# A change to a kernel

A Trainium2 kernel in raw Bass. Each change is traced through the code before it is run; then its result is given, and at the end why.

## The inputs

From the reference program:

~~~python
D_MODEL = 1024
BATCH = 1
SEQ = 256
DEPTH = 2
CHUNK = 64
SB_BLOCK = 128
EPS = 1e-6
GLA_HEADS = 4
GLA_HEAD_K = 64
GLA_HEAD_V = 128
GLA_DK = GLA_HEADS * GLA_HEAD_K
GLA_DV = GLA_HEADS * GLA_HEAD_V
GLA_GATE_RANK = 16
GLA_GATE_NORMALIZER = 16.0
SB_HEADS = 8
SB_HEAD_DIM = 64
SB_D = SB_HEADS * SB_HEAD_DIM
MIX_WIDTH = GLA_DV + SB_D
IN_WIDTH = 2 * GLA_DK + 2 * GLA_DV + GLA_GATE_RANK + 3 * SB_D
CONV_WIDTH = 31
D_FF = -(-8 * D_MODEL // (3 * 256)) * 256
N_EVEN = (DEPTH + 1) // 2
N_ODD = DEPTH // 2
DEPTH_2 = 1
RET_HEADS = 4
RET_QK_DIM = 256
RET_V_DIM = 256
RET_QK = RET_HEADS * RET_QK_DIM
RET_V = RET_HEADS * RET_V_DIM
POOL_WINDOWS = (2, 4, 8, 16)
POOL_GROUPS = 4
POOL_GROUP_DIM = 256
POOL_WIDTH = POOL_GROUPS * POOL_GROUP_DIM
N_BRANCH = 2
IN_WIDTH_2 = 2 * RET_QK + 2 * RET_V + POOL_WIDTH + N_BRANCH * D_MODEL
D_FF_2 = 2816
ROPE_BASE = 10000.0
NORM_EPS = 1e-6
FFN_RES_WEIGHT = 0.5
_drawn_inputs = setup_inputs
def setup_inputs(seed=0):
    out = dict(first_inputs(seed))
    for name, value in second_inputs(seed + 1).items():
        if name != "x":
            out[name + "_2"] = value
    return out
def setup_inputs(seed=0):
    import zlib
    import numpy as np
    out = dict(_drawn_inputs(seed))
    spreads = {}
    factors = {'hy_sb_q_norm': 4.607,
     'hy_sb_k_norm': 5.044,
     'cv_b_pw1': 5.343,
     'cv_ln_b': 5.667,
     'cv_b_pw2': 3.514,
     'norm_ffn1_2': 8.0,
     'norm_mix_2': 5.706,
     'gate_bias_2': 8.0,
     'pool_scale_2': 25.351,
     'norm_ffn2_2': 29.088,
     'norm_final_2': 8.269}
    for name, (base, spread) in spreads.items():
        noise = np.random.default_rng([zlib.crc32(name.encode()), seed]).standard_normal(out[name].shape)
        drawn = base * np.exp(spread * noise) if base else spread * noise
        out[name] = __import__('jax').numpy.asarray(drawn.astype(out[name].dtype))
    for name, factor in factors.items():
        out[name] = (out[name] * factor).astype(out[name].dtype)
    return out
~~~

## The kernel

This version passes the check below. Parts that the changes do not touch are left out, as marked.

~~~python
from contextlib import ExitStack
import concourse.bass as bass
from concourse import mybir
P = 128
D = 1024
T = 256
FC = 11
UC = 2048
R = 4
S = 4
F32 = mybir.dt.float32
F32R = mybir.dt.float32r
ALU = mybir.AluOpType
ACT = mybir.ActivationFunctionType
AXX = mybir.AxisListType.X
EPS = 1e-6
NK = {"ident": 0, "later": 128, "ones": 256, "mask": 384, "rest": 640, "blk": 768}
NKW = 770
PAR = {"mix0": 0, "ffn0": 8, "mix1": 16, "ffn1": 24, "n1": 32, "nm": 40, "n2": 48, "gla": 56, "gq": 57, "gk": 58,
       "b_dw": 59, "ln_g": 67, "ln_b": 75, "pool": 83, "w_dw": 91}
PARW = 91 + 8 * 31
UNITS = {"sq": 2, "sk": 2, "sv": 2, "gqk": 2, "gv": 2, "gr": 2, "hout": 4, "ff0": 33, "pw1": 8, "pw2": 4, "ff1": 33,
         "ffa": 33, "p": 4, "pw": 1, "gp": 8, "q": 4, "k": 4, "v": 4, "gret": 4, "gu": 8, "out2": 4, "ffb": 33}
def build(nc, xin, wst, wg, wg2, cst, par, brow, cosin, rmask, pmat, out):
    NU = wst.shape[0]
    assert NU == sum(UNITS.values())
    with ExitStack() as ctx:
        def sb(name, shape, dt=F32):
            return ctx.enter_context(nc.sbuf_tensor(name, shape, dt))
        class Engine:
            def __init__(self, name):
                self.name, self.items, self.count, self.seen = name, [], 0, {}
                self.sem = ctx.enter_context(nc.semaphore("done_" + name))
            def wait(self, *tokens):
                for tok in tokens:
                    if tok is None:
                        continue
                    if isinstance(tok, list):
                        self.wait(*tok)
                        continue
                    sem, value = tok
                    if self.seen.get(sem.name, 0) < value:
                        self.seen[sem.name] = value
                        self.items.append(lambda e, sem=sem, value=value: e.wait_ge(sem, value))
            def do(self, fn, *tokens, inc=True):
                self.wait(*tokens)
                if not inc:
                    self.items.append(fn)
                    return None
                self.count += 1
                self.items.append(lambda e: fn(e).then_inc(self.sem, 1))
                return self.sem, self.count
        pe, act, dve, pool, sp = Engine("pe"), Engine("act"), Engine("dve"), Engine("pool"), Engine("sp")
        raw = sb("raw", [P, R, UC])
        whi = sb("whi", [P, S, UC], F32R)
        wlo = sb("wlo", [P, S, UC], F32R)
        xh = sb("xh", [P, 8, T], F32R)
        xl = sb("xl", [P, 8, T], F32R)
        yh = sb("yh", [P, 8, T], F32R)
        yl = sb("yl", [P, 8, T], F32R)
        h = sb("h", [P, 2, D])
        kc = sb("kc", [P, NKW])
        pr = sb("pr", [P, PARW])
        st = sb("st", [P, 96])
        sil = sb("sil", [P, 2, T])
        hid = sb("hid", [P, 2, T])
        AR = sb("AR", [P, 14080])
        ps = [ctx.enter_context(nc.psum_tensor(f"ps{i}", [P, 512], F32)) for i in range(8)]
        free = [None] * 8
        def const(name, n=P):
            return kc[:, NK[name]:NK[name] + n]
        def parm(name, k=0, n=1):
            return pr[:, PAR[name] + k:PAR[name] + k + n]
        ident = const("ident")
        slot_sem = [ctx.enter_context(nc.semaphore(f"raw{i}")) for i in range(R)]
        def load(dst, src, *tokens):
            sem = ctx.enter_context(nc.semaphore(f"load{len(sp.items)}"))
            sp.wait(*tokens)
            sp.items.append(lambda e: e.dma_start(dst, src).then_inc(sem, 16))
            return sem, 16
        hi_done, lo_done, unit_done = {}, {}, {}
        loaded = [0]
        split = [0]
        def load_unit():
            v = loaded[0]
            if v < NU and (v < R or v - R in lo_done):
                sp.wait(lo_done.get(v - R))
                sem = slot_sem[v % R]
                sp.items.append(lambda e: e.dma_start(raw[:, v % R, :], wst[v]).then_inc(sem, 16))
                loaded[0] += 1
                return True
            return False
        def pump(most=S):
            while True:
                while load_unit():
                    pass
                most -= 1
                v = split[0]
                if most < 0 or v >= NU or v >= loaded[0] or not (v < S or v - S in unit_done):
                    return
                split[0] += 1
                arrived = (slot_sem[v % R], 16 * (v // R + 1))
                hi_done[v] = act.do(lambda e, v=v: e.copy(whi[:, v % S, :], raw[:, v % R, :]),
                                    arrived, unit_done.get(v - S))
                lo_done[v] = (pool if v in on_pool else dve).do(lambda e, v=v: e.tensor_tensor(wlo[:, v % S, :], raw[:, v % R, :],
                                                                   whi[:, v % S, :].bitcast(F32), ALU.subtract),
                                    hi_done[v], unit_done.get(v - S))
        first = UNITS["sq"] + UNITS["sk"] + UNITS["sv"] + UNITS["gqk"] + UNITS["gv"] + UNITS["gr"] + UNITS["hout"]
        first += UNITS["ff0"]
        on_pool = (first + 3, first + 5, first + 7, first + 9, first + 11)
        at = [0]
        plan, here = {}, [0]
        def later(n, fn):
            plan.setdefault(here[0] + n, []).append(fn)
        def gap():
            for fn in plan.pop(here[0], []):
                fn()
            here[0] += 1
        def gaps_left():
            while plan:
                gap()
        def take(n, ahead=True):
            pump(S if ahead else 1)
            us = list(range(at[0], at[0] + n))
            at[0] += n
            for u in us:
                assert u in lo_done
            return us
        def mm3(o, ah, al, bh, bl, start, stop, skip=False, inc=False):
            pe.do(lambda e: e.matmul(o, ah, bh, start=start, stop=False, skip_group_check=skip), inc=False)
            pe.do(lambda e: e.matmul(o, ah, bl, start=False, stop=False, skip_group_check=skip), inc=False)
            return pe.do(lambda e: e.matmul(o, al, bh, start=False, stop=stop, skip_group_check=skip), inc=inc)
        def mm(o, a, b, start=True, stop=True, skip=False, inc=True, deps=()):
            return pe.do(lambda e: e.matmul(o, a, b, start=start, stop=stop, skip_group_check=skip), *deps, inc=inc)
        def tr(o, i, deps=(), inc=True):
            return pe.do(lambda e: e.transpose(o, i, ident[0:i.shape[0], 0:i.shape[0]]), *deps, inc=inc)
        def A(out_, in_, func, *deps, scale=1.0, bias=0.0, accum=None):
            return act.do(lambda e: e.activation(out_, in_, func, bias=bias, scale=scale, accum_out=accum)
                          if accum is not None else e.activation(out_, in_, func, bias=bias, scale=scale), *deps)
        def tables(name):
            act.do(lambda e: e.preload_act_table_set(name), inc=False)
        def TT(out_, a, b, op, *deps, eng=dve):
            return eng.do(lambda e: e.tensor_tensor(out_, a, b, op), *deps)
        def TS(out_, a, s1, s2, op0, op1, *deps, eng=dve):
            if op1 is None:
                return eng.do(lambda e: e.tensor_scalar(out_, a, s1, None, op0), *deps)
            return eng.do(lambda e: e.tensor_scalar(out_, a, s1, s2, op0, op1), *deps)
        def STT(out_, a, s, b, op0, op1, *deps):
            return dve.do(lambda e: e.scalar_tensor_tensor(out=out_, in0=a, scalar=s, in1=b, op0=op0, op1=op1), *deps)
        def rsqrt(out_, ss, n, *deps):
            a = TS(out_, ss, 1.0 / n, EPS, ALU.mult, ALU.add, *deps)
            return TT(out_, out_, nhalf[:, 0:out_.shape[1]], ALU.pow, a, nhalf_t, eng=pool)
        flip = [0]
        def tbank():
            flip[0] ^= 1
            return 6 + flip[0]
        def xpose_half(src, t, half, dh, dl, gain, ready, *freed):
            b = tbank()
            cols = slice(P * t, P * t + P)
            ks = range(4 * half, 4 * half + 4)
            for i, k in enumerate(ks):
                tok = tr(ps[b][:, 128 * i:128 * i + 128], src[:, 128 * k:128 * k + 128], (ready, free[b]), inc=i == 3)
            if all(gain(k) is None for k in ks):
                src4 = ps[b][:, :].rearrange("p (k c) -> p k c", k=4)
                hi4, lo4 = (x[:, 4 * half:4 * half + 4, cols] for x in (dh, dl))
                a = A(hi4, src4, ACT.Copy, tok, *freed)
                d = TT(lo4, src4, hi4.bitcast(F32), ALU.subtract, a)
            else:
                for i, k in enumerate(ks):
                    a = A(dh[:, k, cols], ps[b][:, 128 * i:128 * i + 128], ACT.Copy, tok, *freed, scale=gain(k))
                for i, k in enumerate(ks):
                    d = STT(dl[:, k, cols], ps[b][:, 128 * i:128 * i + 128], gain(k),
                            dh[:, k, cols].bitcast(F32), ALU.mult, ALU.subtract, a)
            free[b] = d
            return d
        def xpose(src, t, dh, dl, gain, ready, *freed):
            return [xpose_half(src, t, half, dh, dl, gain, ready[half], *freed) for half in range(2)]
        nhalf = sb("nhalf", [P, T])
        nhalf_t = pool.do(lambda e: e.memset(nhalf[:, :], -0.5))
        rstd = st[:, 0:2]
        ss = st[:, 2:4]
        x_ready = [[None, None], [None, None]]
        x_used = [None]
        y_used = [None]
        h_ready = [[None, None], [None, None]]
        rstd_ready = [None, None]
        rstd_used = [None, None]
        junk = AR[:, 13056:14080]
        junk_used = [None]
        def norm(t, name):
            x_ready[t] = xpose(h[:, t, :], t, xh, xl, lambda k: parm(name, k), h_ready[t], x_used[0])
            a = A(junk, h[:, t, :], ACT.Square, *h_ready[t], junk_used[0], accum=ss[:, t:t + 1])
            junk_used[0] = a
            rstd_ready[t] = rsqrt(rstd[:, t:t + 1], ss[:, t:t + 1], D, a, rstd_used[t])
        def in_chunk(evac, second=None, banks=(4, 5), lhs=None):
            us = take(2, not second)
            lh, ll, ready = lhs or (xh, xl, x_ready)
            for t in range(2):
                b = banks[t]
                pe.wait(free[b])
                for j, u in enumerate(us):
                    pe.wait(lo_done[u], ready[t][j])
                    for k in range(4):
                        kk = 4 * j + k
                        tok = mm3(ps[b][:, :], lh[:, kk, P * t:P * t + P], ll[:, kk, P * t:P * t + P],
                                  whi[:, u % S, 512 * k:512 * k + 512], wlo[:, u % S, 512 * k:512 * k + 512],
                                  kk == 0, kk == 7, inc=k == 3)
                    if t == 1:
                        unit_done[u] = tok
                    if j == 1:
                        evac(t, b, tok)
                    if second and t == 0 and j == 0:
                        second()
                        pump()
                    gap()
                    if t == 1 and j == 0:
                        pump()
            return tok
        def out_part(u, t, k0, lh, ll, ready, first, last):
            pe.wait(lo_done[u], ready[t])
            if first:
                pe.wait(free[2 * t], free[2 * t + 1])
            for k in range(2):
                lhs = [x[:, k0 + k, P * t:P * t + P] for x in (lh, ll)]
                for half in range(2):
                    c = 1024 * k + 512 * half
                    tok = mm3(ps[2 * t + half][:, :], lhs[0], lhs[1], whi[:, u % S, c:c + 512],
                              wlo[:, u % S, c:c + 512], first and k == 0, last and k == 1,
                              inc=k == 1 and half == 1)
            if t == 1:
                unit_done[u] = tok
            return tok
        def out_unit(k0, lh, ll, ready, first):
            u, = take(1)
            for t in range(2):
                tok = out_part(u, t, k0, lh, ll, ready, first, False)
            return tok
        def out_last(k0s, lh, ll, readies, weight, following):
            us = take(2)
            for n in range(2):
                tok = out_part(us[n], 0, k0s[n], lh, ll, readies[n], False, n == 1)
            residual(0, tok, weight)
            out_part(us[0], 1, k0s[0], lh, ll, readies[0], False, False)
            if following:
                norm(0, following)
            tok = out_part(us[1], 1, k0s[1], lh, ll, readies[1], False, True)
            residual(1, tok, weight)
            return tok
        def residual(t, tok, weight=1.0):
            for half in range(2):
                cols = slice(512 * half, 512 * half + 512)
                b = 2 * t + half
                if weight == 1.0:
                    d = TT(h[:, t, cols], ps[b][:, :], h[:, t, cols], ALU.add, tok, h_ready[t][half])
                else:
                    d = STT(h[:, t, cols], ps[b][:, :], weight, h[:, t, cols], ALU.mult, ALU.add, tok,
                            h_ready[t][half])
                h_ready[t][half] = free[b] = d
        def square_out(lh, ll, ready, following, ks=(0, 2, 4, 6)):
            def r(k):
                return [ready[t][k * len(ready[t]) // 8] for t in range(2)]
            for n in range(2):
                out_unit(ks[n], lh, ll, r(ks[n]), n == 0)
            return out_last(ks[2:], lh, ll, (r(ks[2]), r(ks[3])), 1.0, following)
        def ffn(name, weight, following):
            ht_ready = {}
            hid_read = [None, None]
            sil_read = [None, None]
            down_done = {}
            def evac(j):
                def f(t, b, tok):
                    a = A(sil[:, t, :], ps[b][:, 0:256], ACT.Silu, tok, rstd_ready[t], sil_read[t],
                          scale=rstd[:, t:t + 1])
                    d = STT(hid[:, t, :], ps[b][:, 256:512], rstd[:, t:t + 1], sil[:, t, :], ALU.mult, ALU.mult,
                            a, hid_read[t])
                    free[b] = sil_read[t] = rstd_used[t] = d
                    hid_done[t] = d
                return f
            def turn(j):
                b = tbank()
                for t in range(2):
                    for k in range(2):
                        tok = tr(ps[b][:, 256 * k + P * t:256 * k + P * t + P], hid[:, t, P * k:P * k + P],
                                 (hid_done[t], free[b]), inc=k == 1)
                    hid_read[t] = tok
                k0 = 2 * (j % 4)
                a = A(yh[:, k0:k0 + 2, :], ps[b][:, :].rearrange("p (k c) -> p k c", k=2), ACT.Copy, tok,
                      down_done.get(j - 4), y_used[0])
                d = TT(yl[:, k0:k0 + 2, :], ps[b][:, :].rearrange("p (k c) -> p k c", k=2),
                       yh[:, k0:k0 + 2, :].bitcast(F32), ALU.subtract, a)
                free[b] = ht_ready[j] = d
            def down(j):
                down_done[j] = out_unit(2 * (j % 4), yh, yl, [ht_ready[j]] * 2, j == 0)
            hid_done = [None, None]
            for j in range(FC):
                if j:
                    later(0, lambda: turn(j - 1))
                x_tok = in_chunk(evac(j), second=(lambda: norm(1, name)) if j == 0 else None)
                if 0 < j < FC - 2:
                    down(j - 1)
            x_used[0] = x_tok
            down(FC - 3)
            turn(FC - 1)
            j = FC - 2
            y_used[0] = out_last([2 * (i % 4) for i in (j, j + 1)], yh, yl, [[ht_ready[i]] * 2 for i in (j, j + 1)],
                                 weight, following)
        def ar(start, *shape):
            n = 1
            for s in shape:
                n *= s
            v = AR[:, start:start + n]
            names = "abcd"[:len(shape)]
            if len(shape) > 1:
                v = v.rearrange(f"p ({' '.join(names)}) -> p {' '.join(names)}",
                                **{c: s for c, s in zip(names, shape)})
            return v
        tok_x = [load(h[:, 0, :], xin[0]), None]
        tok_k = load(kc[:, :], cst)
        tok_p = load(pr[:, :], par)
        load_unit()
        load_unit()
        tok_x[1] = load(h[:, 1, :], xin[1])
        wgr = ar(0, 128)
        wg2s = AR[0:16, 128:384]
        bg = ar(384, 256)
        tok_wg = load(wgr, wg)
        tok_wg2 = load(wg2s, wg2)
        tok_bg = load(bg, brow["b_gate"])
        while load_unit():
            pass
        for t in range(2):
            h_ready[t] = [tok_x[t], tok_x[t]]
        pe.wait(tok_k)
        dve.wait(tok_p, tok_k)
        act.wait(tok_p, tok_k)
        pool.wait(tok_k)
        gqn = ar(640, 2, 512)
        gvn = ar(1664, 2, 512)
        srn = ar(2688, 2, 512)
        svn = ar(3712, 2, 512)
        sqn = ar(4736, 2, 512)
        sqT = ar(5760, 4, T)
        skT = ar(6784, 4, T)
        tmp = ar(7808, 2, 512)
        mixn = ar(8832, 2, D)
        gqT = ar(10880, 2, T)
        la = ar(11392, 2, T)
        zt = ar(11904, 3, 384)
        two = sb("two", [P, 2, 286], F32R)
        wgh, wgl = two[:, 0, 0:256], two[:, 1, 0:256]
        gq8 = st[:, 4:5]
        tables("natural_log_exp_and_others")
        read = {}
        def heads_evac(dst, gain, gain_tok, key):
            def f(t, b, tok):
                a = A(sqn[:, t, :], ps[b][:, :], ACT.Copy, tok, rstd_ready[t], read.get(("sqn", t)),
                      scale=rstd[:, t:t + 1])
                free[b] = a
                q3 = sqn[:, t, :].rearrange("p (h d) -> p h d", h=8)
                t3 = tmp[:, t, :].rearrange("p (h d) -> p h d", h=8)
                s8 = st[:, 8 + 8 * t:16 + 8 * t]
                d = TT(tmp[:, t, :], sqn[:, t, :], sqn[:, t, :], ALU.mult, a, read.get(("tmp", t)))
                d = dve.do(lambda e: e.tensor_reduce(s8, t3, AXX, ALU.add), d)
                d = rsqrt(s8, s8, 64, d)
                d = TT(t3, q3, s8.unsqueeze(2).to_broadcast([P, 8, 64]), ALU.mult, d)
                read[("sqn", t)] = d
                def turned():
                    b2 = tbank()
                    for i in range(4):
                        tk = tr(ps[b2][:, P * i:P * i + P], tmp[:, t, P * i:P * i + P], (d, free[b2]), inc=i == 3)
                    read[("tmp", t)] = tk
                    free[b2] = key[t] = A(dst[:, :, P * t:P * t + P],
                                          ps[b2][:, :].rearrange("p (k c) -> p k c", k=4), ACT.Copy, tk, gain_tok,
                                          scale=gain)
                later(3 if t == 0 else 2, turned)
            return f
        def plain(dst, key, func=ACT.Copy):
            def f(t, b, tok):
                free[b] = key[t] = A(dst[:, t, :], ps[b][:, :], func, tok, rstd_ready[t], scale=rstd[:, t:t + 1])
            return f
        sq_t, sk_t, sv_t, gqk_t, gv_t, gr_t = ([None, None] for _ in range(6))
        norm(0, "mix0")
        pump()
        g_a = act.do(lambda e: e.copy(wgh[:, 0:128], wgr), tok_wg)
        g_d = TT(wgl[:, 0:128], wgr, wgh[:, 0:128].bitcast(F32), ALU.subtract, g_a)
        g_z = [act.do(lambda e, w=w: e.copy(w[:, 128:256], wgr), tok_wg) for w in (wgh, wgl)]
        gq8_t = TS(gq8, parm("gq"), 0.125, None, ALU.mult, None)
        in_chunk(heads_evac(sqT, gq8, gq8_t, sq_t), second=lambda: norm(1, "mix0"))
        in_chunk(heads_evac(skT, parm("gk"), None, sk_t))
        glT = AR[0:16, 13088:13344]
        la2 = la.rearrange("p a b -> p (a b)")
        e1 = ar(7808, 512)
        gl = {}
        def gate_rank():
            b = tbank()
            pe.wait(free[b], g_d, g_z)
            for k in range(8):
                tok = mm3(ps[b][:, 0:256], wgh[:, 16 * k:16 * k + P], wgl[:, 16 * k:16 * k + P], xh[:, k, :],
                          xl[:, k, :], k == 0, k == 7, inc=k == 7)
            free[b] = gl["glT"] = A(glT, ps[b][0:16, 0:256], ACT.Copy, tok, junk_used[0])
        def gate_log():
            b = tbank()
            pe.wait(gl["glT"], tok_wg2, free[b])
            for t in range(2):
                tok = mm(ps[b][:, 256 * t:256 * t + 256], glT[:, P * t:P * t + P], wg2s, inc=t == 1)
            for t in range(2):
                d = STT(la[:, t, :], ps[b][:, 256 * t:256 * t + 256], rstd[:, t:t + 1], bg, ALU.mult, ALU.add, tok,
                        tok_bg, rstd_ready[t])
            free[b] = d
            a = A(e1, la2, ACT.Abs, d, *[read[("tmp", t)] for t in range(2)])
            a = A(e1, e1, ACT.Exp, a, scale=-1.0)
            a = A(e1, e1, ACT.Ln, a, bias=1.0)
            gl["la"] = STT(la2, la2, 0.0, e1, ALU.min, ALU.subtract, a)
        def decays():
            b = tbank()
            pe.wait(free[b], gl["la"])
            for t in range(2):
                tok = mm(ps[b][:, 256 * t:256 * t + 256], const("rest"), la[:, t, :], inc=t == 1)
            gl["e"] = free[b] = A(e1, ps[b][:, :], ACT.Exp, tok, gl["la"], scale=1.0 / 16)
            b = tbank()
            pe.wait(free[b])
            for j in range(2):
                for t in range(2):
# ... lines 424 to 430 left out
        def z_scores(i):
            pr0, j = 64 * (i % 2), i // 2
            kT, qT = skT[pr0:pr0 + 64, j, :], sqT[pr0:pr0 + 64, j, :]
            z = ps[0]
            pe.wait(free[0], *sq_t, *sk_t)
            mm(z[:, 0:256], kT[:, 0:128], qT[:, 0:256], inc=False)
            tok = mm(z[:, 256:384], kT[:, 128:256], qT[:, 128:256])
            ls, kp, w = bufs[i % 2]
            a = A(w, z[:, 0:384], ACT.Abs, tok, zr.get(("w", i - 2)), *[read[("sqn", t)] for t in range(2)])
            a = A(w, w, ACT.Exp, a, scale=-1.0)
            a = A(w, w, ACT.Ln, a, bias=1.0)
            d = STT(ls, z[:, 0:384], 0.0, w, ALU.min, ALU.subtract, a, zr.get(("ls", i - 2)))
            d = TT(kp, ls, z[:, 0:384], ALU.subtract, d, zr.get(("kp", i - 2)))
            free[0] = d
            kd = kp.rearrange("p (a c) -> p a c", a=3)[:, 0:3:2, :]
            zr[("keep", i)] = TT(kd, kd, mask2, ALU.mult, d)
        def z_between(i):
            ls, kp, w = bufs[i % 2]
            bt = ps[1]
            pe.wait(free[1], zr[("keep", i)])
            mm(bt[:, 0:256], const("later"), kp[:, 0:256], start=True, stop=False, skip=True, inc=False)
            mm(bt[:, 128:256], const("ones"), kp[:, 256:384], start=False, stop=False, skip=True, inc=False)
            tok = mm(bt[:, 256:384], const("later"), kp[:, 256:384], start=False, stop=True, skip=True)
# ... lines 454 to 459 left out
        sb_ready = {}
        def z_values(i):
            ls, kp, w = bufs[i % 2]
            bk, c0, rows = 2 + i // 4, 256 * (i // 2 % 2), slice(64 * (i % 2), 64 * (i % 2) + 64)
            pe.wait(free[bk], zr[("weights", i)], *sv_t)
            hc = slice(64 * i, 64 * i + 64)
            mm(ps[bk][rows, c0:c0 + 256], svn[:, 0, hc], w[:, 0:256], start=True, stop=False, skip=True, inc=False)
# ... lines 467 to 473 left out
        def turn_q():
            b = tbank()
            for j in range(2):
                for t in range(2):
                    c = 256 * j + P * t
                    tok = tr(ps[b][:, c:c + P], gqn[:, t, P * j:P * j + P], (gqk_t[t], free[b]),
                             inc=j == 1 and t == 1)
            gl["q"] = free[b] = A(gqT, ps[b][:, :].rearrange("p (j c) -> p j c", j=2), ACT.Copy, tok, scale=0.125)
        def keys():
            e3 = e1.rearrange("p (t c) -> p t c", t=2)
            gl["k"] = TT(gqn[:, :, 256:512], gqn[:, :, 256:512], e3, ALU.mult, gl["e"], *gqk_t)
# ... lines 485 to 487 left out
        def state(n):
            t, c = divmod(n, 2)
            rows = slice(64 * c, 64 * c + 64)
            ub = tbank()
            pe.wait(free[ub], gl["k"], gv_t[t])
            for j in range(2):
                tok = mm(ps[ub][:, 256 * j:256 * j + 256], gqn[rows, t, 256 + P * j:256 + P * j + P],
                         gvn[rows, t, 256 * j:256 * j + 256], inc=j == 1)
            cur, prev = sts[n % 2], sts[(n + 1) % 2]
            for g in range(2):
                rr, cc = slice(64 * g, 64 * g + 64), slice(P * g, P * g + P)
                for j in range(2):
                    uu = ps[ub][rr, 256 * j + P * g:256 * j + P * g + P]
                    if n == 0:
                        d = dve.do(lambda e, o=cur[rr, j, cc], i=uu: e.tensor_copy(o, i), tok, *zer)
                    else:
                        d = STT(cur[rr, j, cc], prev[rr, j, cc], st[rr, 24 + 4 * j + n:25 + 4 * j + n], uu,
                                ALU.mult, ALU.add, tok, gl["dec"], o_done.get(n - 2), s_done.get(n - 1))
            s_done[n] = free[ub] = d
        def queried(n):
            t, c = divmod(n, 2)
            rows = slice(64 * c, 64 * c + 64)
            ob = tbank()
            pe.wait(s_done[n], gl["q"], free[ob])
            for j in range(2):
                o_done[n] = mm(ps[ob][rows, 256 * j:256 * j + 256], gqT[:, j, 64 * n:64 * n + 64],
                               sts[n % 2][:, j, :], inc=j == 1)
            g_done[n] = free[ob] = A(mixn[rows, t, 0:512], ps[ob][rows, :], ACT.Copy, o_done[n])
        gla_out = [None, None]
        def gla_norm(t):
            m = mixn[:, t, 0:512]
            m3 = m.rearrange("p (h d) -> p h d", h=4)
            tp = tmp[:, t, :]
            tp3 = tp.rearrange("p (h d) -> p h d", h=4)
            s4 = st[:, 32 + 4 * t:36 + 4 * t]
            d = TT(tp, m, m, ALU.mult, g_done[2 * t], g_done[2 * t + 1], gl["k"])
            d = dve.do(lambda e: e.tensor_reduce(s4, tp3, AXX, ALU.add), d)
            d = rsqrt(s4, s4, 128, d)
            gla_out[t] = TT(m3, m3, s4.unsqueeze(2).to_broadcast([P, 4, 128]), ALU.mult, d)
        steps = [[] for _ in range(22)]
        first = [2, 3, 5, 7, 8, 10, 12, 13]
# ... lines 529 to 532 left out
        for i in range(8):
            steps[first[i]].append(lambda i=i: z_scores(i))
        steps[1].append(gate_rank)
        steps[4].append(gate_log)
        steps[6].append(decays)
        steps[8].append(turn_q)
        steps[9].append(keys)
        for n, (s0, s1) in enumerate(((10, 11), (11, 13), (13, 14), (14, 15))):
            steps[s0].append(lambda n=n: state(n))
            steps[s1].append(lambda n=n: queried(n))
        steps[14].append(lambda: gla_norm(0))
        for n, fns in enumerate(steps):
            for fn in fns:
                later(n, fn)
        in_chunk(plain(svn, sv_t))
        in_chunk(plain(gqn, gqk_t))
        in_chunk(plain(gvn, gv_t))
        x_used[0] = in_chunk(plain(srn, gr_t))
        gla_norm(1)
        gaps_left()
        tables("silu_and_others")
        for t in range(2):
            gr_t[t] = A(srn[:, t, :], srn[:, t, :], ACT.Silu, gr_t[t])
        y_ready = [None, None]
        for t in range(2):
            m = mixn[:, t, 0:512]
            gla_out[t] = TT(m, m, srn[:, t, :], ALU.mult, gla_out[t], gr_t[t])
        for t in range(2):
            y_ready[t] = [xpose_half(mixn[:, t, :], t, 0, yh, yl, lambda k: parm("gla"), gla_out[t], y_used[0]),
                          [sb_ready[0], sb_ready[1]]]
        y_used[0] = square_out(yh, yl, y_ready, "ffn0", (4, 6, 0, 2))
        arena_free = [y_used[0], list(free)]
        ffn("ffn0", 1.0, "mix1")
        MT, KT = (3, 4, 5, 6), 24
        ND, NP_ = MT[0], len(MT)
        mtaps = [(c, w) for c in range(NP_) for w in range(KT if c == 0 else 31)]
        bp1 = ar(0, 2048)
        bp2 = ar(2048, 1024)
        t_bp1 = load(bp1, brow["b_pw1"], *arena_free)
        t_bp2 = load(bp2, brow["b_pw2"])
        glu = ar(3072, 2, 512)
        upad = ar(4096, 8, 286)
        cv = ar(6384, 8, T)
        sq = ar(8432, 8, T)
        mu = ar(10480, T)
        dg = ar(10736, 2, P)
        u2 = ar(10992, 2, 2, 256)
        wlow = ar(12016, 31 * NP_)
        wdh = sb("wdh", [P, 31 * NP_], F32R)
        z0 = pool.do(lambda e: e.memset(upad[:, :, 0:30], 0.0), *arena_free)
        gl_read, gl_done, up_t = {}, {}, [None] * 8
        cvt = [None] * 8
        wd_a = act.do(lambda e: e.copy(wdh[:, :], parm("w_dw", 31 * ND, 31 * NP_)))
        wd_d = TT(wlow, parm("w_dw", 31 * ND, 31 * NP_), wdh[:, :].bitcast(F32), ALU.subtract, wd_a, *arena_free)
        NDG = 16
        diag_t, diag_used, diag_next = {}, {}, [0]
        def diagonals(most=len(mtaps)):
            while diag_next[0] < most and (diag_next[0] < NDG or diag_next[0] - NDG in diag_used):
                n = diag_next[0]
                o = (slice(None), (n % NDG) // 2, slice(P * (n % 2), P * (n % 2) + P))
                diag_next[0] += 1
                m = 31 * mtaps[n][0] + mtaps[n][1]
                f = diag_used.get(n - NDG)
                a = A(yh[o], ident, ACT.Copy, wd_a, f, y_used[0], scale=wdh[:, m:m + 1].bitcast(F32))
                c = TS(yl[o], ident, wlow[:, m:m + 1], 1.0, ALU.mult, ALU.mult, wd_d, f, y_used[0], eng=pool)
                diag_t[n] = [a, c]
        def glu_evac(j):
            def f(t, b, tok):
                ga, gb = glu[:, t, 0:256], glu[:, t, 256:512]
                bias = bp1[:, 512 * j:512 * j + 512]
                d = STT(glu[:, t, :], ps[b][:, :], rstd[:, t:t + 1], bias, ALU.mult, ALU.add, tok, t_bp1,
                        rstd_ready[t])
                free[b] = rstd_used[t] = d
                a = A(gb, gb, ACT.Sigmoid, d)
                gl_done[j, t] = TT(u2[:, j % 2, t, :], ga, gb, ALU.mult, a, gl_read.get((j - 2, t)))
            return f
        def glu_turn(j):
            b = tbank()
            for t in range(2):
                for k in range(2):
                    tok = tr(ps[b][:, 256 * k + P * t:256 * k + P * t + P], u2[:, j % 2, t, P * k:P * k + P],
                             (gl_done[j, t], free[b]), inc=k == 1)
                gl_read[j, t] = tok
            a = A(upad[:, 2 * j:2 * j + 2, 30:286], ps[b][:, :].rearrange("p (k c) -> p k c", k=2), ACT.Copy, tok, z0)
            free[b] = up_t[2 * j] = up_t[2 * j + 1] = a
        def taps(c, lo, hi, *deps):
            for w in range(lo, hi):
                if cvt[c] is None:
                    d = TS(cv[:, c, :], upad[:, c, w:w + 256], parm("w_dw", 31 * c + w), parm("b_dw", c), ALU.mult, ALU.add,
                           up_t[c], z0)
                else:
                    d = STT(cv[:, c, :], upad[:, c, w:w + 256], parm("w_dw", 31 * c + w), cv[:, c, :], ALU.mult,
                            ALU.add, cvt[c], *deps)
                cvt[c] = d
        vtaps = {c: list(range(KT if c == 3 else 0, 31)) for c in (0, 1, 2, 3, 7)}
        turns = [(0, 1)] * 31 + [(2, 3)] * 4 + [(2, 3, 7)] * 3 + [(2, 7)] * 24 + [(7,)] * 4
        def some_taps(n):
            while n > 0 and turns and all(up_t[c] for c in turns[0]):
                for c in turns.pop(0):
                    w = vtaps[c].pop(0)
                    taps(c, w, w + 1)
                    n -= 1
# ... lines 635 to 637 left out
        def parts(n, *freed):
            hi, lo = u_parts[n]
            a = A(hi, upad[:, MT[n], :], ACT.Copy, up_t[MT[n]], z0, *freed)
            u_t[n] = TT(lo, upad[:, MT[n], :], hi.bitcast(F32), ALU.subtract, a)
# ... lines 642 to 660 left out
        for n, (c, w) in enumerate(mtaps):
            last = w == (KT if c == 0 else 31) - 1
            b = cbi[c]
            if w == 0:
                pe.wait(u_t[c], free[b])
            pe.wait(*diag_t[n])
            o = (slice(None), (n % NDG) // 2, slice(P * (n % 2), P * (n % 2) + P))
            u_h, u_l = (x[:, w:w + 256] for x in u_parts[c])
# ... lines 669 to 686 left out
        y_used[0] = diag_used[len(mtaps) - 1]
        def tcols(t):
            return slice(P * t, P * t + P)
        pe.wait(free[1], free[2])
        sum_t, sub_t, sq_t, dg_t, rs_t = [None] * 2, [None] * 2, [None] * 2, [None] * 2, [None] * 2
        order = [0, 1, 4, 5, 2, 3, 6, 7]
# ... lines 693 to 732 left out
        y_used[0] = square_out(yh, yl, done, "ffn1")
# ... lines 734 to 755 left out
        def p_evac(j):
            def f(t, b, tok):
                free[b] = p_t[j][t] = A(pn[:, t, 512 * j:512 * j + 512], ps[b][:, :], ACT.Copy, tok, rstd_ready[t],
                                        scale=rstd[:, t:t + 1])
            return f
        pl_ready, pn_read = {}, [None]
        def pooled(g):
            b = tbank()
            pe.wait(free[b], *p_t[g // 2], t_pm)
            for c in (2 * g, 2 * g + 1):
                o = 256 * (c % 2)
# ... lines 767 to 777 left out
        def gate_evac(which, j, dst, *freed):
            def f(t, b, tok):
                g_ = dst[:, t, 512 * j:512 * j + 512]
                d = STT(g_, ps[b][:, :], rstd[:, t:t + 1], gb[:, 1024 * which + 512 * j:1024 * which + 512 * j + 512],
                        ALU.mult, ALU.add, tok, rstd_ready[t], t_gb, *freed)
                free[b] = rstd_used[t] = d
                sg_t[(which, j, t)] = A(g_, g_, ACT.Sigmoid, d)
            return f
        mg_t = {}
        def pool_evac(j):
            def f(t, b, tok):
                m = merged[:, t, 512 * j:512 * j + 512]
                free[b] = mg_t[(j, t)] = TT(m, ps[b][:, :], m, ALU.mult, tok, sg_t[(1, j, t)])
            return f
        def merge_evac(j):
            def f(t, b, tok):
                m = merged[:, t, 512 * j:512 * j + 512]
                s_ = sig0[:, t, 512 * j:512 * j + 512]
                d = free[b] = TT(s_, ps[b][:, :], s_, ALU.mult, tok, sg_t[(0, j, t)])
                mg_t[(j, t)] = TT(m, m, s_, ALU.add, d, mg_t[(j, t)])
            return f
# ... lines 799 to 806 left out
        u, = take(1)
        pe.wait(lo_done[u])
        for g in range(4):
            pe.wait(free[g], pl_ready[g])
            for dd in range(2):
                for cc in range(2):
# ... lines 813 to 816 left out
        unit_done[u] = tok
# ... lines 818 to 830 left out
        def v_evac(j):
            def f(t, b, tok):
                free[b] = v_t[j][t] = A(vn[:, t, 512 * j:512 * j + 512], ps[b][:, :], ACT.Copy, tok, rstd_ready[t],
                                        pn_read[0], scale=rstd[:, t:t + 1])
            return f
        def rot_evac(dst, ready):
            def f(t, b, tok):
                x = ps[b][:, :].rearrange("p (h a d) -> p h a d", h=2, a=2)
                o = ro[:, t, :].rearrange("p (h a d) -> p h a d", h=2, a=2)
                w = rtmp[:, :].rearrange("p (h d) -> p h d", h=2)
                cs_, sn = (cosn[:, t, i:i + 1, :].to_broadcast([P, 2, 128]) for i in range(2))
                r_ = rstd[:, t:t + 1]
                d1 = STT(o[:, :, 0, :], x[:, :, 0, :], r_, cs_, ALU.mult, ALU.mult, tok, rstd_ready[t], t_cs,
                         ro_read[t])
                d2 = STT(w, x[:, :, 1, :], r_, sn, ALU.mult, ALU.mult, rt_read[0])
                d1 = TT(o[:, :, 0, :], o[:, :, 0, :], w, ALU.subtract, d1, d2)
                d2 = STT(w, x[:, :, 0, :], r_, sn, ALU.mult, ALU.mult, d1)
                d3 = STT(o[:, :, 1, :], x[:, :, 1, :], r_, cs_, ALU.mult, ALU.mult)
                free[b] = d3
                d = TT(o[:, :, 1, :], o[:, :, 1, :], w, ALU.add, d3)
                rt_read[0] = d
                def turned():
                    b2 = tbank()
                    for i in range(4):
                        tk = tr(ps[b2][:, P * i:P * i + P], ro[:, t, P * i:P * i + P], (d, free[b2]), inc=i == 3)
                    ro_read[t] = tk
                    free[b2] = ready[t] = A(dst[:, :, P * t:P * t + P],
                                            ps[b2][:, :].rearrange("p (k c) -> p k c", k=4), ACT.Copy, tk,
                                            tr_read[0])
                later(2, turned)
# ... lines 861 to 863 left out
        def ret_scores(i, q_r, k_r):
            hh = 2 * (i % 2)
            sb_ = i % 2
            pe.wait(free[sb_], *q_r, *k_r)
            for c in range(2):
                mm(ps[sb_][:, 0:256], kT[:, hh + c, 0:128], qT[:, hh + c, :], start=c == 0, stop=c == 1, inc=False)
            for c in range(2):
                tok = mm(ps[sb_][:, 256:384], kT[:, hh + c, 128:256], qT[:, hh + c, 128:256], start=c == 0,
                         stop=c == 1, inc=c == 1)
            tr_read[0] = tok
            d = TT(sc[sb_], ps[sb_][:, 0:384], rm[:, i, :], ALU.mult, tok, t_rm, pv_t.get(i - 2))
            free[sb_] = sc_t[i] = d
        def ret_values(i):
            vc = slice(256 * i, 256 * i + 256)
            s_ = sc[i % 2]
            pe.wait(sc_t[i], free[2], free[3], *v_t[i // 2])
            c0 = 256 * (i % 2)
            mm(ps[2][:, c0:c0 + 256], s_[:, 0:128], vn[:, 0, vc], inc=False)
            mm(ps[3][:, c0:c0 + 256], s_[:, 128:256], vn[:, 0, vc], start=True, stop=False, inc=False)
            pv_t[i] = mm(ps[3][:, c0:c0 + 256], s_[:, 256:384], vn[:, 1, vc], start=False, stop=True)
# ... lines 884 to 898 left out
        def gret_evac(j):
            def f(t, b, tok):
                a = A(gt, ps[b][:, :], ACT.Silu, tok, rstd_ready[t], gt_read[0], rt_read[0], scale=rstd[:, t:t + 1])
                free[b] = a
                v_ = vn[:, t, 512 * j:512 * j + 512]
                gt_read[0] = gs_t[(j, t)] = TT(v_, v_, gt, ALU.mult, a, ret_t[(j, t)])
            return f
        def ret_turn(t, half):
            y_ready[t][half] = xpose_half(vn[:, t, :], t, half, yh, yl, lambda k: None, gs_t[(half, t)], y_used[0])
        in_chunk(v_evac(0))
        in_chunk(pool_evac(0), banks=(0, 1), lhs=(yh, yl, pool_r))
        y_used[0] = in_chunk(pool_evac(1), banks=(0, 1), lhs=(yh, yl, pool_r))
# ... lines 911 to 922 left out
        y_ready = [[None, None], [None, None]]
# ... lines 924 to 930 left out
        in_chunk(merge_evac(0), banks=(0, 1), lhs=(yh, yl, y_ready))
        z_ready = [[None, None], [None, None]]
        def merged_turn(t, half):
            z_ready[t][half] = xpose_half(merged[:, t, :], t, half, xh, xl, lambda k: None, mg_t[(half, t)],
                                          x_used[0])
        later(1, lambda: merged_turn(0, 0))
        later(2, lambda: merged_turn(1, 0))
        y_used[0] = in_chunk(merge_evac(1), banks=(0, 1), lhs=(yh, yl, y_ready))
        us = take(2)
# ... lines 940 to 947 left out
        us = take(2)
# ... lines 949 to 952 left out
        tok = out_part(us[1], 1, 6, xh, xl, zr1, False, True)
# ... lines 954 to 962 left out
        for t in range(2):
# ... lines 964 to 967 left out
            sem = ctx.enter_context(nc.semaphore(f"stored{t}"))
# ... lines 969 to 975 left out
        def _(e):
            for f in sp.items:
                f(e)
        @block.tensor
        def _(e):
            for f in pe.items:
                f(e)
        @block.scalar
        def _(e):
            for f in act.items:
                f(e)
        @block.vector
        def _(e):
            for f in dve.items:
                f(e)
        @block.gpsimd
        def _(e):
            for f in pool.items:
                f(e)
# ... lines 995 to 997 left out
    cst = np.zeros((128, NKW), np.float32)
# ... lines 999 to 1004 left out
    half = 128
# ... lines 1006 to 1023 left out
def units_in(w):
    n = w.shape[1] // 512
    return w.reshape(2, 4, 128, n, 512).transpose(3, 0, 2, 1, 4).reshape(2 * n, 128, 2048)
def units_out(w):
    n = w.shape[0] // 256
    return w.reshape(n, 2, 128, 1024).transpose(0, 2, 1, 3).reshape(n, 128, 2048)
def units_ffn(wg, wu, wd):
    import numpy as np
    pair = np.stack([wg.reshape(1024, FC, 256), wu.reshape(1024, FC, 256)], axis=2).reshape(1024, FC * 512)
    a, b = units_in(pair), units_out(wd)
    seq = [a[0], a[1]]
    for j in range(1, FC - 2):
        seq += [a[2 * j], a[2 * j + 1], b[j - 1]]
    return seq + [*a[2 * FC - 4:], *b[FC - 3:]]
def layout(i):
    import numpy as np
    cst, cosin, rmask, pmat = constants()
# ... lines 1041 to 1072 left out
    seq += units_ffn(f2[:, :2816], f2[:, 2816:], i["ffn2_w_out_2"][0])
    def cols(x):
        return x.reshape(-1, 128).T
    def twice(x):
        return np.concatenate([x, x]).reshape(128, 1)
# ... lines 1078 to 1083 left out
    def rows(x):
        return np.broadcast_to(x.reshape(1, -1), (128, x.size))
# ... lines 1086 to 1093 left out
def kernel(**inputs):
# ... lines 1095 to 1100 left out
    for name, a in laid.items():
        a = np.ascontiguousarray(a)
        arrays["in_" + name] = a
        aps[name] = nc.dram_tensor("in_" + name, a.shape, mybir.dt.from_np(a.dtype), kind="ExternalInput").ap()
    out = nc.dram_tensor("out_0", (2, 128, 1024), F32, kind="ExternalOutput").ap()
# ... lines 1106 to 1111 left out
~~~

## The check

Each version is built for the chip and then run in the instruction-level simulator with its race detector on. The run must end, and the outputs must be finite and agree with the reference within bounds. A version can fail by a data race, a semaphore race, a deadlock, NaN or inf, wrong values, a read of memory that it has not written, or a refusal by the build. The simulator fills memory that was never written with NaN and refuses most reads of bytes that still belong to an earlier tile.

## Change 1, to the kernel above

~~~diff
--- before.py
+++ after.py
@@ -78,7 +78,7 @@
             sp.wait(*tokens)
             sp.items.append(lambda e: e.dma_start(dst, src).then_inc(sem, 16))
             return sem, 16
-        hi_done, lo_done, unit_done = {}, {}, {}
+        hi_done, lo_done, unit_done, piece_done = {}, {}, {}, {}
         loaded = [0]
         split = [0]
         def load_unit():
@@ -119,8 +119,8 @@
         def gaps_left():
             while plan:
                 gap()
-        def take(n, ahead=True):
-            pump(S if ahead else 1)
+        def take(n, ahead=S):
+            pump(ahead)
             us = list(range(at[0], at[0] + n))
             at[0] += n
             for u in us:
@@ -193,15 +193,16 @@
             junk_used[0] = a
             rstd_ready[t] = rsqrt(rstd[:, t:t + 1], ss[:, t:t + 1], D, a, rstd_used[t])
         def in_chunk(evac, second=None, banks=(4, 5), lhs=None):
-            us = take(2, not second)
+            us = take(2, 1 if second else S)
             lh, ll, ready = lhs or (xh, xl, x_ready)
             for t in range(2):
                 b = banks[t]
                 pe.wait(free[b])
                 for j, u in enumerate(us):
-                    pe.wait(lo_done[u], ready[t][j])
+                    pe.wait(ready[t][j])
                     for k in range(4):
                         kk = 4 * j + k
+                        pe.wait(piece_done.get((u, k), lo_done[u]))
                         tok = mm3(ps[b][:, :], lh[:, kk, P * t:P * t + P], ll[:, kk, P * t:P * t + P],
                                   whi[:, u % S, 512 * k:512 * k + 512], wlo[:, u % S, 512 * k:512 * k + 512],
                                   kk == 0, kk == 7, inc=k == 3)
@@ -216,15 +217,16 @@
                     if t == 1 and j == 0:
                         pump()
             return tok
+        acc = [(0, 1), (2, 3)]
         def out_part(u, t, k0, lh, ll, ready, first, last):
             pe.wait(lo_done[u], ready[t])
             if first:
-                pe.wait(free[2 * t], free[2 * t + 1])
+                pe.wait(*[free[b] for b in acc[t]])
             for k in range(2):
                 lhs = [x[:, k0 + k, P * t:P * t + P] for x in (lh, ll)]
                 for half in range(2):
                     c = 1024 * k + 512 * half
-                    tok = mm3(ps[2 * t + half][:, :], lhs[0], lhs[1], whi[:, u % S, c:c + 512],
+                    tok = mm3(ps[acc[t][half]][:, :], lhs[0], lhs[1], whi[:, u % S, c:c + 512],
                               wlo[:, u % S, c:c + 512], first and k == 0, last and k == 1,
                               inc=k == 1 and half == 1)
             if t == 1:
@@ -249,7 +251,7 @@
         def residual(t, tok, weight=1.0):
             for half in range(2):
                 cols = slice(512 * half, 512 * half + 512)
-                b = 2 * t + half
+                b = acc[t][half]
                 if weight == 1.0:
                     d = TT(h[:, t, cols], ps[b][:, :], h[:, t, cols], ALU.add, tok, h_ready[t][half])
                 else:
@@ -314,26 +316,31 @@
                 v = v.rearrange(f"p ({' '.join(names)}) -> p {' '.join(names)}",
                                 **{c: s for c, s in zip(names, shape)})
             return v
-        tok_x = [load(h[:, 0, :], xin[0]), None]
-        tok_k = load(kc[:, :], cst)
+        h_ready[0][0] = load(h[:, 0, 0:512], xin[0][:, 0:512])
+        tok_i = load(ident, cst[:, 0:P])
+        h_ready[0][1] = load(h[:, 0, 512:1024], xin[0][:, 512:1024])
         tok_p = load(pr[:, :], par)
-        load_unit()
-        load_unit()
-        tok_x[1] = load(h[:, 1, :], xin[1])
+        raw_piece = {}
+        for v, n in ((0, 4), (1, 2)):
+            for k in range(n):
+                cols = slice(UC // n * k, UC // n * (k + 1))
+                raw_piece[v, k] = load(raw[:, v, cols], wst[v][:, cols])
+            loaded[0] += 1
+        tok = load(h[:, 1, :], xin[1])
+        h_ready[1] = [tok, tok]
         wgr = ar(0, 128)
         wg2s = AR[0:16, 128:384]
         bg = ar(384, 256)
         tok_wg = load(wgr, wg)
+        tok_k = load(kc[:, P:NKW], cst[:, P:NKW])
+        while load_unit():
+            pass
         tok_wg2 = load(wg2s, wg2)
         tok_bg = load(bg, brow["b_gate"])
-        while load_unit():
-            pass
-        for t in range(2):
-            h_ready[t] = [tok_x[t], tok_x[t]]
-        pe.wait(tok_k)
-        dve.wait(tok_p, tok_k)
-        act.wait(tok_p, tok_k)
-        pool.wait(tok_k)
+        act.do(lambda e: e.preload_act_table_set("natural_log_exp_and_others"), inc=False)
+        pe.wait(tok_i)
+        dve.wait(tok_p)
+        act.wait(tok_p)
         gqn = ar(640, 2, 512)
         gvn = ar(1664, 2, 512)
         srn = ar(2688, 2, 512)
@@ -349,7 +356,6 @@
         two = sb("two", [P, 2, 286], F32R)
         wgh, wgl = two[:, 0, 0:256], two[:, 1, 0:256]
         gq8 = st[:, 4:5]
-        tables("natural_log_exp_and_others")
         read = {}
         def heads_evac(dst, gain, gain_tok, key):
             def f(t, b, tok):
@@ -379,13 +385,29 @@
                 free[b] = key[t] = A(dst[:, t, :], ps[b][:, :], func, tok, rstd_ready[t], scale=rstd[:, t:t + 1])
             return f
         sq_t, sk_t, sv_t, gqk_t, gv_t, gr_t = ([None, None] for _ in range(6))
-        norm(0, "mix0")
-        pump()
+        def piece(v, n, k):
+            cols = slice(UC // n * k, UC // n * (k + 1))
+            a = act.do(lambda e: e.copy(whi[:, v, cols], raw[:, v, cols]), raw_piece[v, k])
+            d = TT(wlo[:, v, cols], raw[:, v, cols], whi[:, v, cols].bitcast(F32), ALU.subtract, a)
+            for q in range(4 // n * k, 4 // n * (k + 1)):
+                piece_done[v, q] = d
+            hi_done[v], lo_done[v] = a, d
+        for half in range(2):
+            x_ready[0][half] = xpose_half(h[:, 0, :], 0, half, xh, xl, lambda k: parm("mix0", k), h_ready[0][half])
+            piece(0, 4, 2 * half)
+            piece(0, 4, 2 * half + 1)
+        a = junk_used[0] = A(junk, h[:, 0, :], ACT.Square, *h_ready[0], accum=ss[:, 0:1])
+        rstd_ready[0] = rsqrt(rstd[:, 0:1], ss[:, 0:1], D, a)
+        piece(1, 2, 0)
+        piece(1, 2, 1)
+        split[0] = 2
+        gq8_t = TS(gq8, parm("gq"), 0.125, None, ALU.mult, None)
+        in_chunk(heads_evac(sqT, gq8, gq8_t, sq_t), second=lambda: norm(1, "mix0"))
         g_a = act.do(lambda e: e.copy(wgh[:, 0:128], wgr), tok_wg)
         g_d = TT(wgl[:, 0:128], wgr, wgh[:, 0:128].bitcast(F32), ALU.subtract, g_a)
         g_z = [act.do(lambda e, w=w: e.copy(w[:, 128:256], wgr), tok_wg) for w in (wgh, wgl)]
-        gq8_t = TS(gq8, parm("gq"), 0.125, None, ALU.mult, None)
-        in_chunk(heads_evac(sqT, gq8, gq8_t, sq_t), second=lambda: norm(1, "mix0"))
+        for engine in (pe, act, dve, pool):
+            engine.wait(tok_k)
         in_chunk(heads_evac(skT, parm("gk"), None, sk_t))
         glT = AR[0:16, 13088:13344]
         la2 = la.rearrange("p a b -> p (a b)")
@@ -548,19 +570,25 @@
         in_chunk(plain(gqn, gqk_t))
         in_chunk(plain(gvn, gv_t))
         x_used[0] = in_chunk(plain(srn, gr_t))
+        acc[0], acc[1] = (4, 5), (2, 0)
         gla_norm(1)
-        gaps_left()
         tables("silu_and_others")
+        u, = take(1, 0)
+        for t in range(2):
+            out_part(u, t, 4, yh, yl, [sb_ready[0]] * 2, True, False)
+            gap()
+        assert not plan
+        y_ready = [None, None]
         for t in range(2):
             gr_t[t] = A(srn[:, t, :], srn[:, t, :], ACT.Silu, gr_t[t])
-        y_ready = [None, None]
-        for t in range(2):
             m = mixn[:, t, 0:512]
             gla_out[t] = TT(m, m, srn[:, t, :], ALU.mult, gla_out[t], gr_t[t])
+        u, = take(1)
         for t in range(2):
-            y_ready[t] = [xpose_half(mixn[:, t, :], t, 0, yh, yl, lambda k: parm("gla"), gla_out[t], y_used[0]),
-                          [sb_ready[0], sb_ready[1]]]
-        y_used[0] = square_out(yh, yl, y_ready, "ffn0", (4, 6, 0, 2))
+            out_part(u, t, 6, yh, yl, [sb_ready[1]] * 2, False, False)
+            y_ready[t] = xpose_half(mixn[:, t, :], t, 0, yh, yl, lambda k: parm("gla"), gla_out[t], y_used[0])
+        y_used[0] = out_last((0, 2), yh, yl, [y_ready] * 2, 1.0, "ffn0")
+        acc[0], acc[1] = (0, 1), (2, 3)
         arena_free = [y_used[0], list(free)]
         ffn("ffn0", 1.0, "mix1")
         MT, KT = (3, 4, 5, 6), 24
~~~

### Trace

1. The diff, in order.
- `piece_done` is a new dictionary.
- `take` gets a numeric `ahead`, passed to `pump`.
- `in_chunk` waits per 512-column piece of `whi`/`wlo` instead of once per unit.
- `acc` makes the output banks selectable in `out_part` and `residual`; the default (0,1),(2,3) equals the old `2 * t + half`.
- The opening loads change: `h[:, 0]` arrives in two halves, `ident` apart from the rest of `kc`, raw units 0 and 1 in 4 and 2 pieces through `load`, and `h[:, 1]` whole. `tok_k` is waited on later.
- The table preload moves up.
- `piece` splits units 0 and 1 by hand, `split[0] = 2`, and token 0's norm is written out. The gate weight copies move after the first chunk.
- The end of the GLA part uses banks (4,5) and (2,0), begins `out_part` before the last gaps are drained, and then restores `acc`.

2. Pieces and names. `load` names its semaphore by `len(sp.items)` and then appends at least one item, so names stay distinct. About eight more semaphores are added, against the 256 on the core that the Trainium skill's overview gives, of which some are reserved. For v=0, n=4, the columns are 0:512, 512:1024, 1024:1536 and 1536:2048. For v=1, n=2, they are 0:1024 and 1024:2048. Both cover UC=2048.

3. Do the first splits wait for their bytes? `piece(0, 4, 0)` has `act` wait on `raw_piece[0, 0]` at 16. The DVE subtract then waits on the `act` token, so the raw piece is also present for DVE. `piece_done[0, 0]` is that subtract. For v=1, k=0 the q range is 0,1, and for k=1 it is 2,3. Every k that `in_chunk` asks for exists; later units fall back to `lo_done[u]`. The matmul reading piece k therefore follows both of its writers.

4. Reads of constants. The first transposes read `ident`, covered by `pe.wait(tok_i)`. Gains are read after `act.wait(tok_p)` and `dve.wait(tok_p)`. `rsqrt` reads `nhalf` with `nhalf_t` and does not need `kc`. The first scheduled uses of `later`, `ones` and `rest` come after the loop that waits `tok_k` on four engines. The two DMAs into `kc` cover columns 0:128 and 128:770, which are disjoint.

5. Who counts arrivals in the raw slots? `pump` is not in any hunk and still holds
`arrived = (slot_sem[v % R], 16 * (v // R + 1))`.
It counts every load ever made into the slot, with R=4. `load_unit` is what adds to that semaphore: `.then_inc(sem, 16)` with `sem = slot_sem[v % R]`. Previously two `load_unit()` calls loaded units 0 and 1, so slot 0 held 16 after unit 0 and 32 after unit 4. Now `raw_piece[v, k] = load(...)` gives each piece its own semaphore and only `loaded[0] += 1` is done. The values by hand:
- Unit 0: `slot_sem[0]` stays 0. `piece` waits on the private semaphores, so this unit is fine.
- Unit 1: `slot_sem[1]` stays 0, fine for the same reason.
- Units 2 and 3: `while load_unit()` issues them. `slot_sem[2]` and `slot_sem[3]` reach 16, and the waits are 16*(2//4+1)=16, so they are met.
- Unit 4: loaded after `lo_done[0]`; `slot_sem[0]` becomes 16. The wait is 16*(4//4+1)=32.
- Unit 5: `slot_sem[1]` becomes 16, and the wait is 32.

6. Can anything raise `slot_sem[0]` to 32? The next increment comes with unit 8, whose load is preceded by `sp.wait(lo_done.get(v - R))`, which is `lo_done[4]`. `lo_done[4]` waits for `hi_done[4]`, and `hi_done[4]` waits for `slot_sem[0] >= 32`. The cycle is unit 8's load, the low split of unit 4, the high split of unit 4, and unit 8's load again. The private piece semaphores never feed `slot_sem`. Nothing in the printed setup adds the missing 16.

7. Does Python notice this while building? `lo_done[4]` enters the dictionary when the instruction is recorded, so `assert u in lo_done` holds and loading continues on paper to the end. The fault exists only when the streams run.

8. When is it met? With `split[0] = 2`, the second `pump()` inside the first chunk records splits of 2 and 3. Unit 4 additionally needs `unit_done[0]`, which is set in the t=1, j=0 trip; the `pump()` there records `hi_done[4]`. From that point the `act` queue stands at `slot_sem[0] >= 32`, and everything behind it, the evacuations of the first chunk's second token included, never runs. PE, DVE and Pool soon wait for `act` tokens. This is independent of timing.

9. Raw-slot overwrite before that point. Unit 4's DMA waits `lo_done[0]`, the last DVE piece of unit 0. Each DVE piece follows its `act` copy, and the token is the last in DVE's count, so the old readers are finished. No race comes first here.

10. Scratch before that point. `junk` is AR[13056:14080], and the loaded `wgr`, `wg2s` and `bg` lie in AR[0:640], so they do not overlap. `wgh` is now filled after the first chunk, still before `gate_rank`, which waits `g_d` and `g_z`.

11. The tail. `take(1, 0)` asks for unit 12. The preceding chunk uses units 10 and 11, and its `pump()` after `unit_done[10]` may split up to 14, so the assertion holds. Bank 2 or 0 for token 1 is guarded by `free[2]` and `free[0]`; bank 2's final release is in left-out lines of `z_values`. Whether `assert not plan` holds with two gaps depends on left-out lines that fill `steps`, and is not guessed at.

12. Weighing. The slot count mismatch of steps 5 and 6 is certain on every schedule and met within the first chunk, long before the new bank assignment matters. The unseen step list is the only possible competitor, as a build-time assertion. The forecast is a hang: `act` waits for `slot_sem[0]` to reach 32 while it stays at 16.

Verdict before the run: it deadlocks (chance of passing: 2 in 100).

### Result

The version deadlocked.

~~~text
DeadlockException: Deadlock detected!
simulate(): machine quiescent with 41 timeline(s) still parked — deadlock:
  core 0 I-10330: parked on SemWait { wait: SyncWait { sync_type: semaphore, id: 102, ant_name: Some("done_dve"), wait_mode: sem_ge_imm, wait_value: Some(35), wait_reg: None }, receive_overhead_ns: 35 }
  core 0 I-590: parked on SemWait { wait: SyncWait { sync_type: semaphore, id: 102, ant_name: Some("done_dve"), wait_mode: sem_ge_imm, wait_value: Some(36), wait_reg: None }, receive_overhead_ns: 29 }
~~~

## Trying a fix

Steps 5 and 6 found it: unit 4 waits for 32 in `slot_sem[0]`, which holds 16. Its subtract is DVE's count 32, so `done_dve` never reaches 35 or 36. The wait must count only `load_unit` loads, for slot 1 too.

~~~diff
--- before.py
+++ after.py
@@ -100,5 +100,5 @@
                     return
                 split[0] += 1
-                arrived = (slot_sem[v % R], 16 * (v // R + 1))
+                arrived = (slot_sem[v % R], 16 * (v // R + (v % R > 1)))
                 hi_done[v] = act.do(lambda e, v=v: e.copy(whi[:, v % S, :], raw[:, v % R, :]),
                                     arrived, unit_done.get(v - S))
~~~

Units 4 and 5 now wait for 16, units 8 and 9 for 32, while slots 2 and 3 keep their old counts. Unit 8's increment follows `lo_done[4]`, hence follows unit 4's wait, so no semaphore race comes in. Units 0 and 1 never reach this line, because `split[0] = 2`. The remaining risk is the tail with its new banks, which the hang hid and which rests partly on left-out lines; passing is the likelier outcome. Chance of passing: 87 in 100.

The patched version passed the check.

The run confirms that the corrected counts let units 4, 5 and their successors through, and that the tail with its new banks passes in the simulator; the patched version was not run on a chip. The patch cures the fault: each wait again equals the increments issued on its slot up to the load that it guards. It adds no order and gives up no part of the change. The one line mends both slots 0 and 1.

## Why change 1 failed

The rule is arithmetic in the code: a wait's threshold must count every increment up to the load it guards, and none that can come only after the wait has passed. Before the change every raw load went through `load_unit()`, so `v // R + 1` was the exact count on each slot. A chip would hang too, because the missing 16 is never sent; the Trainium skill's page on debugging hangs names unsatisfiable semaphore waits as a usual cause.

The trace in hindsight. The trace's forecast of a hang was right, and steps 5 and 6 decided it.

Step 8 is false in "the second `pump()` inside the first chunk records splits of 2 and 3": `take(2, 1 if second else S)` already calls `pump(1)`, which records unit 2, and the `pump()` after `second()` adds unit 3. Its placing of unit 4 at t=1, j=0 holds. Step 8 is also false in "PE, DVE and Pool soon wait for `act` tokens" for two of the three. DVE's subtract of unit 4 waits for `act`. Pool stops at the `pow` of the second token's `rsqrt` in `heads_evac`, which waits for DVE's count 35, and PE stops at the transposes of that token's `turned()`, which wait for 36. The two waits printed in the message carry these counts.

Step 11 left `assert not plan` and the bank hand-over open, both resting on left-out lines. The failing version reached the simulator, so the assertion held at build. The patched version leaves those lines unchanged and passes, which clears the hand-over in the simulator.

To carry over. When some loads of a ring are moved to private semaphores, recompute every later cumulative threshold on the ring's shared semaphores, starting with the first reuse of each slot whose early load no longer counts.
